# A change to a kernel

A Trainium2 kernel in Tile for eight cores. Each change is traced through the code before it is run; then its result is given, and at the end why.

## The inputs

From the reference program:

~~~python
D_MODEL = 2048
BATCH = 1
SEQ = 256
DEPTH = 1
CHUNK = 64
D_HGRN = D_MODEL // 2
HGRN_HEAD_DIM = 128
HGRN_HEADS = D_HGRN // HGRN_HEAD_DIM
D_POOL = D_MODEL - D_HGRN
POOL_WINDOWS = (2, 4, 8, 16)
N_POOL_GROUPS = len(POOL_WINDOWS)
POOL_GROUP_DIM = D_POOL // N_POOL_GROUPS
D_IN = 4 * D_HGRN + D_POOL
D_FF = 5632
RMS_EPS = 1e-6
kernel_name = "hymba_style_hgrn2_pool_macaron_block"
_drawn_inputs = setup_float32
def setup_float32(seed: int = 0) -> dict:
    key = jax.random.key(0)
    ks = jax.random.split(key, 20)
    n = jax.random.normal
    def gain(k, d):
        return 1.0 + 0.02 * n(k, (DEPTH, d), jnp.float32)
    return {
        "x": n(ks[0], (BATCH, SEQ, D_MODEL), jnp.float32),
        "ffn1_pre_g": gain(ks[1], D_MODEL),
        "ffn1_w_gate": n(ks[2], (DEPTH, D_MODEL, D_FF), jnp.float32) * D_MODEL ** -0.5,
        "ffn1_w_up": n(ks[3], (DEPTH, D_MODEL, D_FF), jnp.float32) * D_MODEL ** -0.5,
        "ffn1_w_down": n(ks[4], (DEPTH, D_FF, D_MODEL), jnp.float32) * D_FF ** -0.5,
        "ffn1_post_g": gain(ks[5], D_MODEL),
        "mix_pre_g": gain(ks[6], D_MODEL),
        "w_in": n(ks[7], (DEPTH, D_MODEL, D_IN), jnp.float32) * D_MODEL ** -0.5,
        "hgrn_lb_logits": n(ks[8], (DEPTH + 1, D_HGRN), jnp.float32),
        "hgrn_g_norm": gain(ks[9], HGRN_HEAD_DIM),
        "w_pool": n(ks[10], (DEPTH, N_POOL_GROUPS, POOL_GROUP_DIM, POOL_GROUP_DIM), jnp.float32) * POOL_GROUP_DIM ** -0.5,
        "pool_scale": gain(ks[11], D_POOL),
        "w_out": n(ks[12], (DEPTH, D_MODEL, D_MODEL), jnp.float32) * D_MODEL ** -0.5,
        "mix_post_g": gain(ks[13], D_MODEL),
        "ffn2_pre_g": gain(ks[14], D_MODEL),
        "ffn2_w_gate": n(ks[15], (DEPTH, D_MODEL, D_FF), jnp.float32) * D_MODEL ** -0.5,
        "ffn2_w_up": n(ks[16], (DEPTH, D_MODEL, D_FF), jnp.float32) * D_MODEL ** -0.5,
        "ffn2_w_down": n(ks[17], (DEPTH, D_FF, D_MODEL), jnp.float32) * D_FF ** -0.5,
        "ffn2_post_g": gain(ks[18], D_MODEL),
    }
def setup_float32(seed=0):
    import zlib
    import numpy as np
    out = dict(_drawn_inputs(seed))
    spreads = {}
    factors = {'ffn1_pre_g': 3.28,
     'ffn1_post_g': 4.731,
     'hgrn_g_norm': 24.148,
     'pool_scale': 18.369,
     'mix_post_g': 10.977,
     'ffn2_pre_g': 18.521,
     'ffn2_post_g': 35.168}
    for name, (base, spread) in spreads.items():
        noise = np.random.default_rng([zlib.crc32(name.encode()), seed]).standard_normal(out[name].shape)
        drawn = base * np.exp(spread * noise) if base else spread * noise
        out[name] = __import__('jax').numpy.asarray(drawn.astype(out[name].dtype))
    for name, factor in factors.items():
        out[name] = (out[name] * factor).astype(out[name].dtype)
    return out
def setup_inputs():
    return {k: jnp.asarray(v).astype(jnp.bfloat16) for k, v in setup_float32(0).items()}
~~~

## The kernel

This version passes the check below. Parts that the changes do not touch are left out, as marked.

~~~python
import numpy as np
import ml_dtypes
from contextlib import ExitStack
import concourse.tile as tile
import concourse.bass as bass
from concourse import mybir
BF = mybir.dt.bfloat16
F32 = mybir.dt.float32
ALU = mybir.AluOpType
ACT = mybir.ActivationFunctionType
ENG = mybir.EngineType
GROUPS = [list(range(8))]
EPS = 1e-6
# ... lines 14 to 27 left out
def _consts():
# ... lines 29 to 42 left out
    ones = (u // 8 == t // 8).astype(np.float32) / 2048.0
    pt = np.zeros((8, n, 3 * n), np.float32)
    for core in range(8):
        w = POOL_W[core // 2]
        ss = np.arange(2 * n)[:, None]
# ... lines 48 to 55 left out
class Sched:
    def __init__(self):
        self.free = dict(T=0.0, V=0.0, A=0.0, G=0.0, N=0.0)
        self.now = 0.0
# ... lines 60 to 63 left out
    def spawn(self, gen, prio, at=0.0):
        self.n += 1
        th = [gen, prio, self.n, None, at]
        self.step(th, None)
# ... lines 68 to 81 left out
    def set(self, key, t):
        self.flags[key] = t
        for th in self.parked.pop(key, ()):
            th[3], th[4] = "N", max(self.now, t)
            self.q.append(th)
    def run(self):
        while self.q:
            best = min(self.q, key=lambda th: (max(th[4], self.free[th[3]]), th[1], th[2]))
            self.q.remove(best)
            self.now = max(self.now, best[4], self.free[best[3]])
            self.step(best, self.now)
        assert not self.parked, list(self.parked)
def kernel(tc, ins, outs):
# ... lines 95 to 98 left out
    ones_d = nc.inline_tensor(ones_np, name="ones")
    pt_d = nc.inline_tensor(pt_np, name="pt")
    V, A, G, T, D = nc.vector, nc.scalar, nc.gpsimd, nc.tensor, nc.sync
    with ExitStack() as es:
        wp = es.enter_context(tc.tile_pool(name="w", bufs=1))
        sp = es.enter_context(tc.tile_pool(name="s", bufs=1))
        tp = es.enter_context(tc.tile_pool(name="t", bufs=2))
        px = tc.tile_pool(name="x", bufs=1)
        xp = px.__enter__()
        pp = es.enter_context(tc.tile_pool(name="ps", bufs=8, space=bass.MemoryType.PSUM))
        def bank(shape, dt=F32):
            return pp.tile(shape, dt, name="bank", tag="bank")
        pid = D.partition_id()
        gu = wp.tile([128, 16, 1408], BF, name="gu")
        wd = wp.tile([128, 6, 2048], BF, name="wd")
        win = wp.tile([128, 16, 768], BF, name="win")
        wo = wp.tile([128, 2, 2048], BF, name="wo")
        xb = [xp.tile([128, 2048], BF, name=f"xb{h}") for h in range(2)]
        cst = sp.tile([128, C_N], BF, name="cst")
# ... lines 118 to 124 stand in the diff
        gnb = sp.tile([128, 128], BF, name="gnb")
        psc = sp.tile([1, 128], BF, name="psc")
        ptm = sp.tile([128, 3, 128], BF, name="ptm")
        wpl = sp.tile([128, 2, 128], BF, name="wpl")
        paced = []
        def load(o, i, depth=None):
            ins_ = D.dma_start(out=o, in_=i)
# ... lines 132 to 139 left out
        def load_gu(n, k0, k1, depth=None):
            for k in range(k0, k1):
                for j, w in enumerate(("gate", "up")):
                    src = ins[f"ffn{n}_w_{w}"][0].rearrange("(k p) f -> p k f", p=128)
                    load(gu[:, k, j * 704 : (j + 1) * 704], src[:, k], depth)
        def load_wd(n, depth=None):
            src = ins[f"ffn{n}_w_down"][0]
            for c in range(2):
                for k in range(6):
                    p = 128 if k < 5 else 64
                    load(wd[0:p, k, c * 1024 : (c + 1) * 1024], src[k * 128 : k * 128 + p, c * 1024 : (c + 1) * 1024], depth)
        wv = ins["w_in"][0].rearrange("(k p) c -> p k c", p=128)
        grp = nc.s_assert_within(pid >> 1, 0, 3)
        def load_win(depth):
            for dst, sec in ((0, 1), (1, 0), (2, 2), (3, 3)):
                for k in range(0, 16, 4):
                    load(win[:, k : k + 4, dst * 128 : (dst + 1) * 128], wv[:, k : k + 4, bass.ds(pid * 128 + sec * 1024, 128)], depth)
            for k in range(0, 16, 4):
                load(win[:, k : k + 4, 512:768], wv[:, k : k + 4, bass.ds(grp * 256 + 4096, 256)], depth)
        def load_wo(depth):
            for c in range(2):
                for j in range(2):
                    load(wo[:, j, c * 1024 : (c + 1) * 1024], ins["w_out"][0][bass.ds(pid * 128 + j * 1024, 128), c * 1024 : (c + 1) * 1024], depth)
        load(cst[:, 0:128], cst_d[:, 0:128])
        load(gp16[:], ins["ffn1_pre_g"][0].rearrange("(k p) -> k p", p=128))
        for c in range(2):
            load(xb[0][:, c * 1024 : (c + 1) * 1024], ins["x"][0, 0:128, c * 1024 : (c + 1) * 1024])
# ... lines 167 to 173 stand in the diff
            load(xsb[:, h], xv[bass.ds(pid * 128 + h * 1024, 128), :])
        for i, nm in enumerate(("ffn1_post_g", "mix_pre_g", "mix_post_g", "ffn2_pre_g", "ffn2_post_g")):
            load(g5[:, i], ins[nm][0].rearrange("(b c) -> b c", b=8))
# ... lines 177 to 190 stand in the diff
        keys = [(kind, st, h) for st in range(3) for h in range(2) for kind in ("a", "g")]
        semof = dict(zip(keys, cc.sems))
        mhalf = sp.tile([128, 1], F32, name="mhalf")
        gall = sp.tile([128, 5, 256], BF, name="gall")
        ggx = sp.tile([128, 2, 256], F32, name="ggx")
        gT = sp.tile([128, 16], F32, name="gT")
        xT1 = [xp.tile([128, 16, 128], BF, name=f"xT1_{h}") for h in range(2)]
# ... lines 198 to 204 stand in the diff
        mix = {}
        S = Sched()
        LAT = 0.2
        def op(eng, ready, dur, fn):
            now = yield (eng, ready)
            fn()
            S.free[eng] = now + dur
            return now + dur + LAT
        def mm(n):
            return n / 1950.0
        def v1(n):
            return 0.075 + n * 1.04e-3
        def v2(n):
            return 0.075 + n * 0.52e-3
        def ac(n):
            return 0.09 + n * 0.83e-3
        def gp(n):
            return 0.12 + n * 2.0e-3
        def either(ready, n, fv, fa):
            if max(S.free["A"], ready) <= max(S.free["V"], ready):
                t = yield from op("A", ready, ac(n), fa)
            else:
                t = yield from op("V", ready, v1(n), fv)
            return t
        def copy_any(ready, n, o, i):
            t = yield from either(ready, n, lambda: V.tensor_copy(o, i), lambda: A.copy(o, i))
            return t
        def rms_pow(ready, ms_ap, scale, eps, r, n=1):
            v = tp.tile([128, n], F32, name=f"rv{n}")
            t = yield from op(
                "V", ready, v1(n), lambda: V.tensor_scalar(out=v[:], in0=ms_ap, scalar1=scale, scalar2=eps, op0=ALU.mult, op1=ALU.add)
            )
            m = mhalf[:] if n == 1 else mhalf[:].to_broadcast([128, n])
            t = yield from op("G", t, 0.45 + 2e-3 * n, lambda: G.tensor_tensor(out=r, in0=v[:], in1=m, op=ALU.pow))
            return t
# ... lines 240 to 242 left out
        def x_quad(h, q, ready):
            box = {}
            def f():
                box["ps"] = bank([128, 4, 128], BF)
                for j in range(4):
                    kt = q * 4 + j
                    T.transpose(box["ps"][:, j], xb[h][:, kt * 128 : (kt + 1) * 128], ident)
            t = yield from op("T", ready, 4 * mm(128), f)
            def fv():
                V.tensor_tensor(
                    out=xT1[h][:, q * 4 : q * 4 + 4],
                    in0=box["ps"][:],
                    in1=gT[:, q * 4 : q * 4 + 4].unsqueeze(2).to_broadcast([128, 4, 128]),
                    op=ALU.mult,
                )
            def fa():
                for j in range(4):
                    kt = q * 4 + j
                    A.activation(xT1[h][:, kt], box["ps"][:, j], ACT.Copy, scale=gT[:, kt : kt + 1])
            S.spawn(x_evac(h, q, t, fv, fa), h)
        def x_evac(h, q, t, fv, fa):
            if q % 2 == 0:
                t = yield from op("V", t, v1(512), fv)
            else:
                t = yield from op("A", t, 4 * ac(128), fa)
            S.set(("xT", h, q), t)
        def x_stats(h, ready):
            junk = xp.tile([128, 2048], BF, name="junk")
            ss = sp.tile([128, 1], F32, name=f"ss0{h}")
            t = yield from op("A", ready, ac(2048), lambda: A.activation(junk[:], xb[h][:], ACT.Square, accum_out=ss[:]))
            r = sp.tile([128, 1], F32, name=f"r0{h}")
            t = yield from rms_pow(t, ss[:], 1.0 / 2048, EPS, r[:])
            S.set(("r", 0, h), t)
            mix["r", 0, h] = r
        CW = (256, 256, 192)
        def ffn(st, h, lhs, k_major):
            banks = [None] * 3
            def gmm(k, c):
                if banks[c] is None:
                    banks[c] = bank([128, 512])
                w = CW[c]
                T.matmul(
                    banks[c][:, 0 : 2 * w].rearrange("p (a b) -> p a b", a=2),
                    lhsT=lhs(k),
                    rhs=gu[:, k].rearrange("p (a b) -> p a b", a=2)[:, :, c * 256 : c * 256 + w],
                    start=k == 0,
                    stop=k == 15,
# ... lines 290 to 296 stand in the diff
                    order = [(k, c) for k in range(16) for c in range(3)]
            seen = set()
            for k, c in order:
                if st == 0 and c == 0 and k % 4 == 0:
                    yield ("flag", ("xT", h, k // 4))
                t = yield from op("T", arr["gu", st, k], mm(2 * CW[c]), lambda: gmm(k, c))
                if k == 15:
                    S.spawn(h_chunk(st, h, c, banks[c], hT, t), h)
            S.set(("gu done", st, h), t)
            for c in range(3):
                yield ("flag", ("hT", st, h, c))
            y = tp.tile([128, 2048], BF, name="ysb")
            for c in range(4):
                box = {}
                def dmm(k):
                    if k == 0:
                        box["b"] = bank([128, 512])
                    T.matmul(box["b"][:], lhsT=hT[:, k], rhs=wd[:, k, c * 512 : (c + 1) * 512], start=k == 0, stop=k == 5)
                for k in range(6):
                    t = yield from op("T", arr["wd", st, c // 2], mm(512), lambda: dmm(k))
                S.spawn(evac(st, h, c, y, box["b"], t), h)
            for c in range(4):
                t = yield ("flag", ("y", st, h, c))
            yield from c_send(st, h, y)
        def evac(st, h, c, y, b, t):
            t = yield from copy_any(t, 512, y[:, c * 512 : (c + 1) * 512], b[:])
# ... lines 323 to 338 stand in the diff
                for j in range(2):
                    k = c * 2 + j
                    T.transpose(box["ps"][:, j], hh[h][:, k * 128 : (k + 1) * 128], ident)
            t = yield from op("T", t, 2 * mm(128), f)
            t = yield from copy_any(t, 256, hT[:, c * 2 : c * 2 + 2], box["ps"][:])
            S.set(("hT", st, h, c), t)
        def c_send(st, h, y):
            a = a2a[h]
            def f():
                inc = cc.remote_dma_broadcast_einops(
                    a[:], y[:].rearrange("p (b c) -> p b c", b=8), remote_sem=semof["a", st, h], rearrange="R (S p) b c -> S (p b) R c"
                )
                cc.wait_inc(semof["a", st, h], inc, acquire=[a[:]])
            t = yield from op("G", S.now, 0.1, f)
            S.spawn(chain(st, h, t + 2.6), h)
        def c_gather(st, h, o, i, t):
            def f():
                inc = cc.remote_dma_broadcast_einops(o, i, remote_sem=semof["g", st, h], repeat="R p f -> S p R f")
                cc.wait_inc(semof["g", st, h], inc, acquire=[o])
            t = yield from op("G", t, 0.1, f)
            return t + 2.6
        def chain(st, h, t):
            a, last, half = a2a[h], st == 2, st != 1
# ... lines 362 to 379 stand in the diff
            t = yield from rms_pow(t, box["b"][:], k, k * EPS, r[:])
            x1 = sp.tile([128, 256], BF if last else F32, name=f"x{st}_{h}")
            def fx():
                V.scalar_tensor_tensor(out=x1[:], in0=box["yg"][:], scalar=r[:], in1=xres[h], op0=ALU.mult, op1=ALU.add)
                xres[h] = x1[:]
# ... lines 385 to 501 stand in the diff
        def setup1(t):
            for i0, i1 in ((0, 2), (2, 4), (4, 5)):
                box = {}
                def f():
                    box["b"] = bank([128, (i1 - i0) * 256])
                    T.matmul(
                        box["b"][:], lhsT=cst[0:8, C_SEL : C_SEL + 128], rhs=g5[:, i0:i1].rearrange("p a b -> p (a b)"), start=True, stop=True
                    )
                t1 = yield from op("T", t, mm(512), f)
                yield from copy_any(t1, 512, gall[:, i0:i1].rearrange("p a b -> p (a b)"), box["b"][:])
            t1 = S.now
            for st in range(2):
                yield from op(
                    "V", t1, v1(256), lambda: V.tensor_tensor(out=ggx[:, st], in0=gall[:, 2 * st], in1=gall[:, 2 * st + 1], op=ALU.mult)
                )
            for h in range(2):
                S.spawn(make_xg(0, h, xsb[:, h], t1), 3)
            S.set("setup1", S.now + 1)
        def setup2(t):
            box = {}
            def f():
                box["l"] = bank([128, 2], BF)
                T.transpose(box["l"][:], lbl[:], ident[0:2, 0:2])
                box["p"] = bank([128, 1])
                T.matmul(box["p"][:], lhsT=psc[:], rhs=cst[0:1, C_SEL : C_SEL + 1], start=True, stop=True)
            t = yield from op("T", t, 0.2, f)
            l = sp.tile([128, 2], F32, name="l")
            d = sp.tile([128, 1], F32, name="ld")
            B = sp.tile([128, 1], F32, name="Bc")
            Ac = sp.tile([128, 1], F32, name="Ac")
            nB = sp.tile([128, 1], F32, name="nB")
            pscT = sp.tile([128, 1], F32, name="pscT")
            def f1():
                V.tensor_copy(l[:], box["l"][:])
                V.tensor_copy(pscT[:], box["p"][:])
                V.tensor_tensor(out=d[:], in0=l[:, 0:1], in1=l[:, 1:2], op=ALU.subtract)
            t = yield from op("V", t, 0.4, f1)
            t = yield from op("A", t, 0.2, lambda: A.activation(d[:], d[:], ACT.Tanh, scale=0.5))
            def f2():
                V.tensor_scalar(out=B[:], in0=d[:], scalar1=-0.25, scalar2=0.25, op0=ALU.mult, op1=ALU.add)
                V.tensor_scalar(out=Ac[:], in0=d[:], scalar1=0.25, scalar2=0.75, op0=ALU.mult, op1=ALU.add)
                V.tensor_scalar(out=nB[:], in0=d[:], scalar1=0.25, scalar2=-0.25, op0=ALU.mult, op1=ALU.add)
            t = yield from op("V", t, 0.4, f2)
            mix.update(A=Ac, B=B, nB=nB, psc=pscT)
            S.set("setup2", t)
        def mt(shape, dt, name):
            return mix["pool"].tile(shape, dt, name=name)
        def proj(h, o, n, token_major, t):
            lhs = lhs_ag(h)
            box = {}
            def f(k):
                if k == 0:
                    box["b"] = bank([128, n])
                w = win[:, k, o : o + n]
                if token_major:
                    T.matmul(box["b"][:], lhsT=lhs(k), rhs=w, start=k == 0, stop=k == 15)
                else:
                    T.matmul(box["b"][:], lhsT=w, rhs=lhs(k), start=k == 0, stop=k == 15)
            for k in range(0, 16, 2):
# ... lines 561 to 571 stand in the diff
                "A", t, ac(128), lambda: A.activation(kT[:], th[:], ACT.Identity, scale=mix["nB"][:], bias=mix["B"][:])
            )
            t = yield from op(
                "V",
                t,
                v1(128),
                lambda: V.tensor_scalar(out=P[:], in0=th[:], scalar1=mix["B"][:], scalar2=mix["A"][:], op0=ALU.mult, op1=ALU.add),
            )
            mix["kT", h] = kT
# ... lines 581 to 587 stand in the diff
                m = 1 << lv
                def sides(ap):
                    w = ap.rearrange("p (b s m) -> p b s m", s=2, m=m)
                    return w[:, :, 0], w[:, :, 1]
                Pl, Pr = sides(P[:])
                Sl, Sr = sides(Sx[:])
                kl, _ = sides(kT[:])
                _, qr = sides(qT[:])
                xkl, _ = sides(xk[h][:, lv])
                _, xqr = sides(xq[h][:, lv])
                nb = 64 // m
                def f():
                    if lv == 0:
                        V.tensor_copy(xkl, kl)
                    else:
                        V.tensor_tensor(out=xkl, in0=Sl, in1=kl, op=ALU.mult)
                    V.tensor_tensor(out=xqr, in0=Pr, in1=qr, op=ALU.mult)
                    V.tensor_tensor(out=Sl, in0=Sl, in1=Pr[:, :, m - 1 : m].to_broadcast([128, nb, m]), op=ALU.mult)
                    V.tensor_tensor(out=Pr, in0=Pr, in1=Pl[:, :, m - 1 : m].to_broadcast([128, nb, m]), op=ALU.mult)
                t = yield from op("V", t - LAT, 0.67, f)
            if h == 1:
                t = yield from op("V", t - LAT, v1(128), lambda: V.tensor_tensor(out=xq[h][:, 7], in0=P[:], in1=qT[:], op=ALU.mult))
            S.set(("prod", h), t)
            if h == 0:
                yield from m_state(h, t)
        def m_state(h, t):
            kl = mt([128, 128], BF, "kl")
            t = yield from op("G", t, 0.38, lambda: G.tensor_tensor(out=kl[:], in0=mix["Sx", h][:], in1=mix["kT", h][:], op=ALU.mult))
            box = {}
            def f():
                box["b"] = bank([128, 128], BF)
                T.transpose(box["b"][:], kl[:], ident)
            t = yield from op("T", t, mm(128), f)
            klt = mt([128, 128], BF, "klt")
            t = yield from op("A", t, ac(128), lambda: A.copy(klt[:], box["b"][:]))
            yield ("flag", ("v", h))
            def f2():
                box["c"] = bank([128, 128])
                T.matmul(box["c"][:], lhsT=klt[:], rhs=mix["v", h][:], start=True, stop=True)
            t = yield from op("T", t, mm(128), f2)
            stt = sp.tile([128, 128], BF, name="state")
            t = yield from op("A", t, ac(128), lambda: A.copy(stt[:], box["c"][:]))
# ... lines 630 to 651 stand in the diff
                yield ("flag", ("u", 0))
            box = {}
            def f1():
                box["p"] = bank([128, 2, 128])
                for c in range(2):
                    T.matmul(box["p"][:, c], lhsT=u[:, c * 128 : (c + 1) * 128], rhs=ptm[:, h], start=True, stop=h == 0)
                    if h == 1:
                        T.matmul(box["p"][:, c], lhsT=mix["u", 0][:, c * 128 : (c + 1) * 128], rhs=ptm[:, 2], start=False, stop=True)
            t = yield from op("T", t, (2 + 2 * h) * mm(128), f1)
            pl = mt([128, 2, 128], BF, "pl")
            t = yield from op("A", t, ac(256), lambda: A.copy(pl[:], box["p"][:]))
            def f2():
                box["y"] = bank([128, 128])
                for c in range(2):
                    T.matmul(box["y"][:], lhsT=wpl[:, c], rhs=pl[:, c], start=c == 0, stop=c == 1)
            t = yield from op("T", t, 2 * mm(128), f2)
            oT = mix["oT", h]
            t = yield from op("A", t, ac(128), lambda: A.activation(oT[:, 1], box["y"][:], ACT.Copy, scale=mix["psc"][:]))
            S.set(("pool", h), t)
        def mixer(h):
            yield ("flag", "mpool")
            yield ("flag", "setup2")
            t = yield ("flag", ("ag", 0, h))
            mix["Sx", h] = Sx = mt([128, 128], F32, "Sx")
            mix["oT", h] = oT = mt([128, 2, 128], BF, "oT")
            yield from op("G", t - 2, 0.3, lambda: G.memset(Sx[:], 1.0))
            fb, t1 = yield from proj(h, 0, 128, False, t)
            S.spawn(m_prod(h, fb, t1), 2 + h)
            qb, t1 = yield from proj(h, 128, 128, False, t)
            mix["qb", h] = qb
            S.set(("qb", h), t1)
            vb, t1 = yield from proj(h, 256, 256, True, t)
            S.spawn(m_vg(h, vb, t1), h)
            ub, t1 = yield from proj(h, 512, 256, True, t)
# ... lines 686 to 690 left out
            for j in (0, 1):
                box = {}
                def f():
                    box["g"] = bank([128, 4, 128])
                    for i in range(4):
                        lv = j * 4 + i
                        if lv < 7:
                            T.matmul(box["g"][:, i], lhsT=xk[h][:, lv], rhs=xq[h][:, lv], start=True, stop=True)
                        else:
                            T.matmul(box["g"][:, i], lhsT=mix["kT", h][:], rhs=mix["qT", h][:], start=True, stop=True)
                t1 = yield from op("T", t, 4 * mm(128), f)
# ... lines 702 to 723 left out
            for j in range(2):
                t = yield from op("T", tt[j], 5 * mm(128), lambda: fo(j))
            ob = box["o"]
            junk = mt([128, 128], BF, "jo")
            sso = mt([128, 1], F32, "sso")
            t = yield from op("A", t, ac(128) + 0.1, lambda: A.activation(junk[:], ob[:], ACT.Square, accum_out=sso[:]))
            ro = sp.tile([128, 1], F32, name=f"ro{h}")
            t = yield from rms_pow(t, sso[:], 1.0 / 128, EPS, ro[:])
            yr = mt([128, 128], BF, "yr")
            yield ("flag", ("gs", h))
            t = yield from op(
                "V",
                t,
                v1(128),
                lambda: V.scalar_tensor_tensor(out=yr[:], in0=ob[:], scalar=ro[:], in1=mix["gs", h][:], op0=ALU.mult, op1=ALU.mult),
            )
            def ft():
                box["t"] = bank([128, 128], BF)
                T.transpose(box["t"][:], yr[:], ident)
            t = yield from op("T", t, mm(128), ft)
            t = yield from op("V", t, v1(128), lambda: V.tensor_copy(oT[:, 0], box["t"][:]))
            yield ("flag", ("pool", h))
            t = max(t, S.now)
            y = tp.tile([128, 2048], BF, name="ysb")
            for c in range(4):
                def fw(j):
                    if j == 1:
                        box["w"] = bank([128, 512])
                    T.matmul(box["w"][:], lhsT=oT[:, j], rhs=wo[:, j, c * 512 : (c + 1) * 512], start=j == 1, stop=j == 0)
                for j in (1, 0):
                    t1 = yield from op("T", max(t, arr["wo"]), mm(512), lambda: fw(j))
                S.spawn(evac(1, h, c, y, box["w"], t1), h)
            for c in range(4):
                yield ("flag", ("y", 1, h, c))
# ... lines 758 to 778 stand in the diff
            arr["gu", 2, k] = 60.0 + 1.092 * k
        for c in range(2):
            arr["wd", 0, c] = 29.3 + 4.37 * c
            arr["wd", 2, c] = 78.0 + 4.4 * c
# ... lines 783 to 785 left out
        with tc.manual_schedule(engines={ENG.PE, ENG.DVE, ENG.Activation, ENG.Pool, ENG.SP}):
            setup0()
            S.free["T"] = 3.5
            S.spawn(x_prep(0, (4.95, 5.8)), 0)
            S.spawn(x_prep(1, (11.7, 11.7)), 1)
            S.spawn(x_stats(0, 8.5), 2)
            S.spawn(x_stats(1, 13.5), 2)
            S.spawn(setup1(37.0), 1)
            S.spawn(setup2(38.0), 3)
            for h in range(2):
                S.spawn(half_thread(h), h)
                S.spawn(store(h), 3)
            S.spawn(late_loads(), 2)
            S.run()
~~~

## The check

Each version is built for the chip and then run in the instruction-level simulator with its race detector on. The run must end, and the outputs must be finite and agree with the reference within bounds. A version can fail by a data race, a semaphore race, a deadlock, NaN or inf, wrong values, a read of memory that it has not written, or a refusal by the build. The simulator fills memory that was never written with NaN and refuses most reads of bytes that still belong to an earlier tile. Tile gives a tile its slot at its first write; tiles of one tag take their slots in the order in which the code first writes them, while other ready work may be reordered; a deadlock over slots is found when the kernel is built.

## Change 1, to the kernel above

~~~diff
--- before.py
+++ after.py
@@ -118,7 +118,6 @@
         ident = cst[:, 0:128]
         gp16 = sp.tile([16, 128], BF, name="gp16")
         ones = sp.tile([128, 128], F32, name="ones")
-        onef = sp.tile([128, 128], BF, name="onef")
         g5 = sp.tile([8, 5, 256], BF, name="g5")
         xsb = sp.tile([128, 2, 256], BF, name="xsb")
         lbl = sp.tile([2, 128], BF, name="lbl")
@@ -167,7 +166,7 @@
         load_gu(1, 0, 4)
         load(xb[1][:], ins["x"][0, 128:256])
         load_gu(1, 4, 16)
-        load_wd(1, 6)
+        load_wd(1, 4)
         load(ones[:], ones_d[:, :])
         xv = ins["x"][0].rearrange("t (b c) -> (t b) c", b=8)
         for h in range(2):
@@ -177,14 +176,13 @@
         load(cst[:, 128:], cst_d[:, 128:])
         load(lbl[:], ins["hgrn_lb_logits"][:, :])
         load(psc[:], ins["pool_scale"][:, :])
-        load_win(6)
+        load_win(3)
         load(gnb[:], ins["hgrn_g_norm"][:].partition_broadcast(128))
         load(ptm[:].rearrange("p a b -> p (a b)"), pt_d[:, :, :].rearrange("g p c -> (g p) c")[bass.ds(pid * 128, 128), :])
         load(wpl[:], ins["w_pool"][0, 0].rearrange("(j p) d -> p j d", p=128))
-        load_wo(6)
+        load_wo(3)
         a2a = [sp.tile([128, 8, 256], BF, name=f"a2a{h}") for h in range(2)]
-        ag = [sp.tile([128, 8, 16, 18], BF, name=f"ag{h}") for h in range(2)]
-        fin = [g[:].rearrange("p r t j -> p r (t j)")[:, :, 0:256] for g in ag]
+        ag = [sp.tile([128, 8, 256], BF, name=f"ag{h}") for h in range(2)]
         cc = es.enter_context(
             tc.collective(replica_groups=GROUPS, shared_outs=[t[:] for t in a2a + ag], sems=12)
         )
@@ -198,7 +196,7 @@
         xk = [sp.tile([128, 7, 128], BF, name=f"xk{h}") for h in range(2)]
         xq = [sp.tile([128, 8, 128], BF, name=f"xq{h}") for h in range(2)]
         hh = [sp.tile([128, 768], BF, name=f"hh{h}") for h in range(2)]
-        msg = [sp.tile([128, 16, 18], BF, name=f"msg{h}") for h in range(2)]
+        stt4 = [sp.tile([128, 2, 4], F32, name=f"stt4{h}") for h in range(2)]
         warm = sp.tile([128, 512], BF, name="warm")
         xres = [xsb[:, 0], xsb[:, 1]]
         xg = [None, None]
@@ -290,7 +288,9 @@
                 )
             hT = tp.tile([128, 6, 128], BF, name="hT")
             if st == 0:
-                order = [(k, c) for k in range(16) for c in range(3)]
+                kk = 16 if k_major else 8
+                order = [(k, c) for k in range(kk) for c in range(3)]
+                order += [(k, c) for c in range(3) for k in range(kk, 16)]
             else:
                 order = [(k, c) for c in range(3) for k in range(16)]
                 if k_major:
@@ -323,16 +323,24 @@
             S.set(("y", st, h, c), t)
         def h_chunk(st, h, c, b, hT, t):
             w, o = CW[c], c * 256
-            yield ("flag", ("r", st, h))
-            r = mix["r", st, h]
             sg = tp.tile([128, 256], BF, name="sg")
-            t = yield from op("A", t, ac(w), lambda: A.activation(sg[:, 0:w], b[:, 0:w], ACT.Silu, scale=r[:]))
-            t = yield from op(
-                "V",
-                t,
-                v1(w),
-                lambda: V.scalar_tensor_tensor(out=hh[h][:, o : o + w], in0=b[:, w : 2 * w], scalar=r[:], in1=sg[:, 0:w], op0=ALU.mult, op1=ALU.mult),
-            )
+            if st == 0:
+                yield ("flag", ("r", st, h))
+                r = mix["r", st, h]
+                t = yield from op("A", t, ac(w), lambda: A.activation(sg[:, 0:w], b[:, 0:w], ACT.Silu, scale=r[:]))
+                t = yield from op(
+                    "V",
+                    t,
+                    v1(w) + 0.06,
+                    lambda: V.scalar_tensor_tensor(
+                        out=hh[h][:, o : o + w], in0=b[:, w : 2 * w], scalar=r[:], in1=sg[:, 0:w], op0=ALU.mult, op1=ALU.mult
+                    ),
+                )
+            else:
+                t = yield from op("A", t, ac(w), lambda: A.activation(sg[:, 0:w], b[:, 0:w], ACT.Silu))
+                t = yield from op(
+                    "V", t, v1(w), lambda: V.tensor_tensor(out=hh[h][:, o : o + w], in0=b[:, w : 2 * w], in1=sg[:, 0:w], op=ALU.mult)
+                )
             box = {}
             def f():
                 box["ps"] = bank([128, 2, 128], BF)
@@ -362,18 +370,18 @@
             s1 = tp.tile([128, 4, 256], BF, name="s1")
             t = yield from op("V", t, v2(1024), lambda: V.tensor_tensor(out=s1[:], in0=a[:, 0:4], in1=a[:, 4:8], op=ALU.add))
             s2 = tp.tile([128, 2, 256], BF, name="s2")
-            t = yield from op("V", t, v2(512), lambda: V.tensor_tensor(out=s2[:], in0=s1[:, 0:2], in1=s1[:, 2:4], op=ALU.add))
+            t = yield from op("V", t - 0.05, v2(512), lambda: V.tensor_tensor(out=s2[:], in0=s1[:, 0:2], in1=s1[:, 2:4], op=ALU.add))
             s3 = tp.tile([128, 256], F32, name="s3")
-            t3 = yield from op("V", t, v1(256), lambda: V.tensor_tensor(out=s3[:], in0=s2[:, 0], in1=s2[:, 1], op=ALU.add))
+            t3 = yield from op("V", t - 0.05, v1(256), lambda: V.tensor_tensor(out=s3[:], in0=s2[:, 0], in1=s2[:, 1], op=ALU.add))
             junk = tp.tile([128, 256], BF, name="jk")
-            ss = tp.tile([128, 1], F32, name="ssy")
-            t = yield from op("A", t3, ac(256) + 0.1, lambda: A.activation(junk[:], s3[:], ACT.Square, accum_out=ss[:]))
+            s4 = stt4[h][:, st % 2]
+            t = yield from op("A", t3, ac(256) + 0.1, lambda: A.activation(junk[:], s3[:], ACT.Square, accum_out=s4[:, 0:1]))
             box = {}
             yield ("flag", "setup1")
-            S.spawn(chain_side(st, h, s3, t3, box), h)
+            S.spawn(chain_side(st, h, s3, t3, box, s4), h)
             def f():
                 box["b"] = bank([128, 1])
-                T.matmul(box["b"][:], lhsT=ones[:], rhs=ss[:], start=True, stop=True)
+                T.matmul(box["b"][:], lhsT=ones[:], rhs=s4[:, 0:1], start=True, stop=True)
             t = yield from op("T", t, 0.1, f)
             k = 4.0 if half else 1.0
             r = sp.tile([128, 1], F32, name=f"ry{st}{h}")
@@ -385,117 +393,105 @@
             yield ("flag", ("side", st, h))
             if last:
                 t = yield from op("V", t, v1(256), fx)
-                t = yield from c_gather(st, h, fin[h], x1[:], t)
+                t = yield from c_gather(st, h, ag[h][:], x1[:], t)
                 S.set(("out", h), t)
                 return
-            xn = tp.tile([128, 256], BF, name="xn")
-            yield ("flag", ("xg", st, h))
+            w = sp.tile([128, 3], F32, name=f"w{h}")
+            def fw():
+                m = box["m"]
+                V.scalar_tensor_tensor(out=w[:, 0:1], in0=m[:, 1:2], scalar=r[:], in1=m[:, 0:1], op0=ALU.mult, op1=ALU.add)
+                V.scalar_tensor_tensor(out=w[:, 1:2], in0=w[:, 0:1], scalar=r[:], in1=m[:, 2:3], op0=ALU.mult, op1=ALU.add)
+            t = yield from op("V", max(t, S.now), 0.33, fw)
+            r1 = sp.tile([128, 1], F32, name=f"rx{st}{h}")
+            v = tp.tile([128, 1], F32, name="rv1")
             t = yield from op(
                 "V",
-                t,
+                t - LAT,
+                0.07,
+                lambda: V.tensor_scalar(out=v[:], in0=w[:, 1:2], scalar1=0.0, scalar2=EPS, op0=ALU.max, op1=ALU.add),
+            )
+            tg = yield from op("G", t, 0.5, lambda: G.tensor_tensor(out=r1[:], in0=v[:], in1=mhalf[:], op=ALU.pow))
+            xp_ = tp.tile([128, 256], F32, name="xpre")
+            yield ("flag", ("xg", st, h))
+            yield from op(
+                "V",
+                t - LAT,
                 v1(256),
-                lambda: V.scalar_tensor_tensor(out=xn[:], in0=box["yg2"][:], scalar=r[:], in1=xg[h][:], op0=ALU.mult, op1=ALU.add),
-            )
-            S.spawn(chain_x1(st, h, fx, x1, t), h)
+                lambda: V.scalar_tensor_tensor(out=xp_[:], in0=box["yg2"][:], scalar=r[:], in1=xg[h][:], op0=ALU.mult, op1=ALU.add),
+            )
+            xn = tp.tile([128, 256], BF, name="xn")
+            t = yield from op(
+                "V", tg, 0.2, lambda: V.tensor_scalar(out=xn[:], in0=xp_[:], scalar1=r1[:], scalar2=None, op0=ALU.mult)
+            )
             def ft():
                 box["ps"] = bank([128, 2, 128], BF)
                 for ct in range(2):
                     T.transpose(box["ps"][:, ct], xn[:, ct * 128 : (ct + 1) * 128], ident)
             t = yield from op("T", t, 2 * mm(128), ft)
-            m = msg[h]
+            m = tp.tile([128, 16, 2, 8], BF, name="m")
             t = yield from op(
                 "V",
                 t,
-                v1(128),
-                lambda: V.tensor_copy(
-                    m[:, :, 0:16].rearrange("p t (c b) -> p c t b", c=2), box["ps"][:].rearrange("p c (t b) -> p c t b", b=8)
+                0.2,
+                lambda: V.tensor_copy(m[:].rearrange("p t c b -> p c t b"), box["ps"][:].rearrange("p c (t b) -> p c t b", b=8)),
+            )
+            t = yield from c_gather(st, h, ag[h][:], m[:].rearrange("p t c b -> p (t c b)"), t)
+            S.set(("ag", st, h), t)
+            t = S.now + 0.5
+            t = yield from op("V", t, v1(256), fx)
+            if st == 0:
+                yield from make_xg(1, h, x1[:], t)
+        def chain_side(st, h, s3, t, box, s4):
+            box["yg"] = yg = tp.tile([128, 256], F32, name="yg")
+            t = yield from op("V", t, v1(256), lambda: V.tensor_tensor(out=yg[:], in0=s3[:], in1=gall[:, 2 * st], op=ALU.mult))
+            if st == 2:
+                S.set(("side", st, h), t)
+                return
+            junk = tp.tile([128, 256], BF, name="jk")
+            junk2 = tp.tile([128, 256], BF, name="jk2")
+            ta = yield from op("A", t, ac(256) + 0.1, lambda: A.activation(junk[:], yg[:], ACT.Square, accum_out=s4[:, 2:3]))
+            xr = xres[h]
+            tv = yield from op(
+                "V",
+                t,
+                v1(256) + 0.1,
+                lambda: V.scalar_tensor_tensor(
+                    out=junk2[:], in0=yg[:], scalar=2.0, in1=xr, op0=ALU.mult, op1=ALU.mult, accum_out=s4[:, 1:2]
                 ),
             )
-            yield ("flag", ("ssx", st, h))
-            t = yield from c_gather(st, h, ag[h][:].rearrange("p r t j -> p r (t j)"), m[:].rearrange("p t j -> p (t j)"), max(t, S.now))
-            S.set(("ag", st, h), t)
-            yield from rstat(st, h, t)
-        def chain_side(st, h, s3, t, box):
-            box["yg"] = tp.tile([128, 256], F32, name="yg")
-            if st < 2:
-                box["yg2"] = tp.tile([128, 256], F32, name="yg2")
-                yield from op("V", t, v1(256), lambda: V.tensor_tensor(out=box["yg2"][:], in0=s3[:], in1=ggx[:, st], op=ALU.mult))
-            t = yield from op("V", t, v1(256), lambda: V.tensor_tensor(out=box["yg"][:], in0=s3[:], in1=gall[:, 2 * st], op=ALU.mult))
-            S.set(("side", st, h), t)
-        def chain_x1(st, h, fx, x1, t):
-            t = yield from op("V", t - LAT, v1(256), fx)
-            junk = tp.tile([128, 256], BF, name="jk2")
-            ss = tp.tile([128, 1], F32, name="ssx")
-            t1 = yield from op("A", t, ac(256) + 0.1, lambda: A.activation(junk[:], x1[:], ACT.Square, accum_out=ss[:]))
-            hi, lo = msg[h][:, 0, 16:17], msg[h][:, 0, 17:18]
+            yield ("flag", ("xg", st, h))
             def f():
-                V.tensor_copy(hi, ss[:])
-                V.tensor_tensor(out=lo, in0=ss[:], in1=hi, op=ALU.subtract)
-            t1 = yield from op("V", t1, 0.27, f)
-            S.set(("ssx", st, h), t1)
-            if st == 0:
-                yield from make_xg(1, h, x1[:], t + 3)
+                box["m"] = bank([128, 3])
+                T.matmul(box["m"][:], lhsT=ones[:], rhs=s4[:, 1:4], start=True, stop=True)
+            tm = yield from op("T", max(ta, tv), 0.1, f)
+            box["yg2"] = tp.tile([128, 256], F32, name="yg2")
+            t = yield from op("V", tv - LAT, v1(256), lambda: V.tensor_tensor(out=box["yg2"][:], in0=s3[:], in1=ggx[:, st], op=ALU.mult))
+            S.set(("side", st, h), max(t, tm))
         def make_xg(st, h, x, t):
             w = sp.tile([128, 256], F32, name=f"xg{h}")
+            junk = tp.tile([128, 256], BF, name="jk3")
+            yield from op(
+                "A", t, ac(256) + 0.1, lambda: A.activation(junk[:], x, ACT.Square, accum_out=stt4[h][:, st % 2, 3:4])
+            )
             t = yield from op("G", t, gp(256), lambda: G.tensor_tensor(out=w[:], in0=x, in1=gall[:, 2 * st + 1], op=ALU.mult))
             xg[h] = w
             S.set(("xg", st, h), t)
-        def rstat(st, h, t):
-            g = tp.tile([128, 2, 8, 16], BF, name="gst")
-            src = ag[h][:].rearrange("p r t j -> p r (t j)")[:, :, 16:18]
-            msk = ones[:].rearrange("p (t b) -> p t b", b=8)[:, :, 0]
-            def f():
-                for i in range(2):
-                    V.tensor_tensor(
-                        out=g[:, i],
-                        in0=msk.unsqueeze(1).to_broadcast([128, 8, 16]),
-                        in1=src[:, :, i : i + 1].to_broadcast([128, 8, 16]),
-                        op=ALU.mult,
-                    )
-            t = yield from op("V", t, 2 * v1(128), f)
-            box = {}
-            def fm():
-                box["b"] = bank([128, 1])
-                for i in range(2):
-                    T.matmul(box["b"][:], lhsT=g[:, i].rearrange("p r t -> p (r t)"), rhs=onef[:, 0:1], start=i == 0, stop=i == 1)
-            t = yield from op("T", t, 0.1, fm)
-            r = sp.tile([128, 1], F32, name=f"rx{st}{h}")
-            t = yield from rms_pow(t, box["b"][:], 1.0, EPS, r[:])
-            mix["r", st + 1, h] = r
-            S.set(("r", st + 1, h), t)
-            if st == 0:
-                d = tp.tile([128, 2, 128], BF, name="rdg")
-                def fd():
-                    V.tensor_scalar(out=d[:, 0], in0=ident, scalar1=r[:], scalar2=None, op0=ALU.mult)
-                    V.scalar_tensor_tensor(out=d[:, 1], in0=ident, scalar=r[:], in1=d[:, 0], op0=ALU.mult, op1=ALU.subtract)
-                t = yield from op("V", t, 0.45, fd)
-                def fr():
-                    box["r"] = bank([128, 128])
-                    for i in range(2):
-                        T.matmul(box["r"][:], lhsT=onef[:], rhs=d[:, i], start=i == 0, stop=i == 1)
-                t = yield from op("T", t, 2 * mm(128), fr)
-                rr = sp.tile([128, 128], F32, name=f"rr{h}")
-                t = yield from op("A", t, ac(128), lambda: A.copy(rr[:], box["r"][:]))
-                mix["rr", h] = rr
-                S.set(("rr", h), t)
         def lhs_ag(h):
             def f(k):
                 b, ct = k // 2, k % 2
-                return ag[h][:].rearrange("p r t j -> p (r t) j")[:, :, ct * 8 + b]
+                return ag[h][:].rearrange("p r (t j) -> p (r t) j", j=16)[:, :, ct * 8 + b]
             return f
         def setup0():
             V.memset(warm[:], 0.0)
             V.memset(mhalf[:], -0.5)
             wb = bank([128, 512])
-            for _ in range(7):
+            for _ in range(10):
                 T.matmul(wb[:], lhsT=warm[:, 0:128], rhs=warm[:], start=True, stop=True)
-            G.memset(onef[:], 1.0)
             G.memset(wd[64:128, 5, :], 0.0)
             for h in range(2):
                 G.memset(hh[h][:, 704:768], 0.0)
                 G.memset(xk[h][:], 0.0)
                 G.memset(xq[h][:], 0.0)
-                G.memset(msg[h][:], 0.0)
             gps = bank([128, 16], BF)
             T.transpose(gps[:], gp16[:], ident[0:16, 0:16])
             V.tensor_copy(gT[:], gps[:])
@@ -561,11 +557,8 @@
                 t2 = yield from op("T", max(t, arr["win", o]), 2 * mm(n), lambda: (f(k), f(k + 1)))
             return box["b"], t2
         def m_prod(h, fb, t):
-            yield ("flag", ("rr", h))
-            rr = mix["rr", h][:]
             th = mt([128, 128], F32, "th")
-            t = yield from op("V", t, v1(128), lambda: V.tensor_tensor(out=th[:], in0=fb[:], in1=rr, op=ALU.mult))
-            t = yield from op("A", t, ac(128), lambda: A.activation(th[:], th[:], ACT.Tanh, scale=0.5))
+            t = yield from op("A", t, ac(128), lambda: A.activation(th[:], fb[:], ACT.Tanh, scale=0.5))
             P = mt([128, 128], F32, "P")
             kT = mt([128, 128], BF, "kT")
             yield from op(
@@ -581,7 +574,7 @@
             yield ("flag", ("qb", h))
             qb = mix["qb", h]
             qT = mt([128, 128], BF, "qT")
-            t = yield from op("V", max(t, S.now), v1(128), lambda: V.tensor_tensor(out=qT[:], in0=qb[:], in1=rr, op=ALU.mult))
+            t = yield from op("A", max(t - 0.2, S.now), ac(128), lambda: A.copy(qT[:], qb[:]))
             mix["qT", h] = qT
             Sx = mix["Sx", h]
             for lv in range(7):
@@ -630,22 +623,18 @@
             mix["state"] = stt
             S.set("state", t)
         def m_vg(h, b, t):
-            yield ("flag", ("r", 1, h))
-            r = mix["r", 1, h]
             v = mt([128, 128], BF, "v")
-            t1 = yield from op("A", t, ac(128), lambda: A.activation(v[:], b[:, 0:128], ACT.Copy, scale=r[:]))
+            t1 = yield from op("A", t, ac(128), lambda: A.copy(v[:], b[:, 0:128]))
             mix["v", h] = v
             S.set(("v", h), t1)
             gs = mt([128, 128], F32, "gs")
-            t1 = yield from op("A", t, ac(128), lambda: A.activation(gs[:], b[:, 128:256], ACT.Silu, scale=r[:]))
+            t1 = yield from op("A", t, ac(128), lambda: A.activation(gs[:], b[:, 128:256], ACT.Silu))
             t1 = yield from op("G", t1, gp(128), lambda: G.tensor_tensor(out=gs[:], in0=gs[:], in1=gnb[:], op=ALU.mult))
             mix["gs", h] = gs
             S.set(("gs", h), t1)
         def m_pool(h, b, t):
             u = sp.tile([128, 256], BF, name=f"u{h}")
-            yield ("flag", ("r", 1, h))
-            r = mix["r", 1, h]
-            t = yield from op("A", t, ac(256), lambda: A.activation(u[:], b[:], ACT.Copy, scale=r[:]))
+            t = yield from op("A", t, ac(256), lambda: A.copy(u[:], b[:]))
             mix["u", h] = u
             S.set(("u", h), t)
             if h == 1:
@@ -758,21 +747,21 @@
             yield from c_send(1, h, y)
         def late_loads():
             yield ("flag", ("gu done", 0, 1))
-            load_gu(2, 0, 16, 6)
+            load_gu(2, 0, 16, 4)
             px.__exit__(None, None, None)
             mix["pool"] = es.enter_context(tc.tile_pool(name="m", bufs=2, reuse_waits="tile"))
             S.set("mpool", S.now)
             yield ("flag", ("y", 0, 1, 3))
-            load_wd(2, 6)
+            load_wd(2, 3)
         def half_thread(h):
-            yield from ffn(0, h, lambda k: xT1[h][:, k], True)
+            yield from ffn(0, h, lambda k: xT1[h][:, k], h == 0)
             yield from mixer(h)
             yield ("flag", ("ag", 1, h))
             yield from ffn(2, h, lhs_ag(h), h == 0)
         def store(h):
             yield ("flag", ("out", h))
             ov = out[0, h * 128 : (h + 1) * 128].rearrange("(r t) (b c) -> (t b) r c", r=8, b=8)
-            D.dma_start(out=ov, in_=fin[h])
+            D.dma_start(out=ov, in_=ag[h][:])
         arr = {}
         for k in range(16):
             arr["gu", 0, k] = 6.9 + 1.092 * k + (1.6 if k >= 4 else 0)
~~~

### Trace

1. Hunks in order.
 - `onef` goes.
 - The pacing depths of `load_wd`, `load_win`, `load_wo` shrink.
 - `ag[h]` becomes [128, 8, 256] and `fin` goes.
 - `msg` is replaced by `stt4[h]`, [128, 2, 4] F32.
 - The st 0 order for `k_major` False becomes 8 k-tiles interleaved, then per c.
 - `h_chunk` scales by `r` only at st 0.
 - `chain` puts its sum in `s4[:, 0:1]`, predicts the next mean square through `w`, `v`, `r1`, and sends a normalised `xn` as tile `m`.
 - `chain_side` makes two sums and a [128, 3] bank. `make_xg` makes a third sum.
 - `chain_x1` and `rstat` go.
 - `lhs_ag` uses step 16, and there are ten warm matmuls.
 - `m_prod`, `m_vg`, `m_pool` drop `rr` and `r`.
 - `late_loads` depths, `half_thread`'s flag and `store`'s source change.

2. Removed names: does a printed line still wait for them? The flags `("r", 1, h)`, `("r", 2, h)`, `("rr", h)`, `("ssx", st, h)` were set in removed blocks. Their waits in `m_vg`, `m_pool`, `m_prod`, `chain` and `h_chunk` are removed, or guarded by `if st == 0:`. `("r", 0, h)` is still set in `x_stats`. The `onef` users `rstat` and the memset are both gone. Lines 686-690 and 702-723 are left out and cannot be read.

3. FFN order for h = 1, st 0: `kk` = 8. Trips are (0,0), (0,1), (0,2) up to (7,2), then (8,0) to (15,0), (8,1) to (15,1), (8,2) to (15,2). Each (k,c) occurs once, 48 in all. Each bank opens at k = 0 with `start`, closes at k = 15, and `h_chunk` spawns there. The three groups have separate banks, so no `first_mm` clears another group's bits. The flag waits at c = 0, k = 0, 4, 8, 12 precede every use of those quads by c = 1 and 2. `banks[c]` is set when passed.

4. The algebra. `ones` holds 1/2048 within each block of eight partitions, so `m` is a token mean over 2048 features.
 - `s4[:, 1:2]` is the sum of 2·yg·x, `s4[:, 2:3]` of yg², `s4[:, 3:4]` of x².
 - `fw` forms w0 = m1·r + m0 and w1 = w0·r + m2, which is mean((x + r·yg)²).
 - Then `xpre` = yg2·r + xg with ggx = post·pre gain, and `xn` = xpre·r1, the fully normalised input.

 At st 0 the half factor sits in `r` through k = 4, and `fx` uses the same `r`. So dropping the later scales in `h_chunk`, `m_vg` and the projections is consistent, and `Tanh` keeps `scale=0.5`.

5. Who writes s4 before `rhs=s4[:, 1:4]`? Column 2 is written by the ACT op `ta`, column 1 by the Vector op `tv`, both issued in `chain_side` before the matmul. Column 3 is written by `make_xg`, issued before its GpSimd op and before `S.set(("xg", st, h), t)`, on which `chain_side` waits. For st 1, `make_xg(1, ...)` runs in `chain(0)` and uses slot 1. For st 2 slot 0 is reused, only column 0, and Tile orders that write after the earlier reads. No unwritten column is read. `w[:, 2:3]` is never written, and no printed line reads it.

6. Does `fx` still get the right residual? `xr = xres[h]` is taken at generator time, before `fx` of the same stage replaces it. `fx` is now emitted after the gather; `make_xg(1, h, x1[:], t)` follows it. At st 2, `yg` exists before the early return sets `side`.

7. Operands of `fw`: `m = box["m"]` is a PSUM bank. The first instruction has `in0=m[:, 1:2]` and `in1=m[:, 0:1]`, two tensor inputs from PSUM. The Trainium skill's PSUM page allows one, says a second is read as zeros and that no error is reported. The second instruction has only `m[:, 2:3]` there. Does zero for m0 reach the result? m0 is twice the mean of yg·x. With random weights, y and x are nearly uncorrelated over 2048 features, about 0.022 per token.
 - At st 0: |r·yg| near 2.37, so the cross term is about 0.1 against 1 + 5.6, under 2 percent of the mean square and under 1 percent of `r1`.
 - At st 1: post gain about 11 against x of about 2.6, giving about 1.2 against 127, half a percent in `r1`.

 Either deviation is one factor per token. The FFN and mixer outputs are normalised again by `ry`, which cancels most of such a factor, and the residual path uses `x1`, not `xn`. So even silent zeros give small deviations. The printed lines do not show whether the build rejects the form.

8. Other operands. The `scalar_tensor_tensor` with `accum_out` takes SBUF tensors and an F32 accumulator. `tensor_scalar` with `max`, then `add`, reads SBUF. The `pow` on GpSimd has both inputs in SBUF. The `m` copy reads bf16 PSUM and writes SBUF with three free dims. `A.copy(qT[:], qb[:])` reads PSUM on ACT. All start at partition 0, so no quadrants differ.

9. Layout of `ag`. The source tile flattens (t c b) to 256. `lhs_ag` splits 256 into t = 16 by j = 16 and picks j = ct·8 + b: for k = 0 j = 0, k = 7 j = 11, k = 15 j = 15. The merge (r t) is legal since r steps 256 = 16·16. The last gather sends `x1`, [128, 256], into the same shape, and `store` reads [128, 8, 256], matching `(t b) r c`.

10. Cross-core reuse. A peer sends the st 1 gather after it has every a2a st 1 block, which each core sends after its mixer projections read `ag`. An a2a rewrite follows a gather that derives from every core's `s1`. The dependence of `m` on `xn`, `yg2`, `s3` and `s1` keeps that order.

11. Slots. Tag `yg` has two slots: the third first write, chain (1,0), needs `fx` of (0,0), issued earlier on Vector. `yg` of (1,1) needs `fx` of (0,1), issued directly after its gather, before mixer 1 starts. `rv1` shares shape and tag with `rms_pow`. `w0` and `w1` have their st 0 readers issued long before st 1. `box["m"]` is freed by `fw`, which needs only the [128, 1] matmul, spaced by few banks. SBUF: removed are `onef`, part of `ag`, `msg`, `gst`, `rdg`, `rr`; added are `xpre`, `m`, `jk3` and small tiles, so there is no visible growth.

12. Pacing depths: lines 132-139 are left out, so the mechanism is unseen; only the numbers fall.

13. Weighing. The riskiest new access is `in1=m[:, 0:1]` beside `in0=m[:, 1:2]`. A refusal would be met first; silent zeros would be damped by `ry` as in step 7. Other accesses close, the s4 read through the `xg` flag. The forecast is a pass, with a refusal over that operand pair as the main alternative.

Verdict before the run: it passes the check (chance of passing: 69 in 100).

### Result

The version was refused by the build.

~~~text
ValueError: I-634: both tensor inputs of this Vector instruction are in PSUM, and the engine takes the second as zeros. Copy one of them to SBUF first
I-634 was traced at kernel.py:477
~~~

## Trying a fix

Step 7 found the operand pair: I-634 refuses the first instruction of `fw`, with `in0=m[:, 1:2]` and `in1=m[:, 0:1]` both in the PSUM bank `box["m"]`. The message's 477 is kernel.py's own numbering: counted from the hunk headers it would be `xg[h] = w`, no instruction. No other printed Vector instruction has two PSUM tensor inputs.

~~~diff
--- before.py
+++ after.py
@@ -400,5 +400,6 @@
             def fw():
                 m = box["m"]
-                V.scalar_tensor_tensor(out=w[:, 0:1], in0=m[:, 1:2], scalar=r[:], in1=m[:, 0:1], op0=ALU.mult, op1=ALU.add)
+                V.tensor_copy(w[:, 2:3], m[:, 0:1])
+                V.scalar_tensor_tensor(out=w[:, 0:1], in0=m[:, 1:2], scalar=r[:], in1=w[:, 2:3], op0=ALU.mult, op1=ALU.add)
                 V.scalar_tensor_tensor(out=w[:, 1:2], in0=w[:, 0:1], scalar=r[:], in1=m[:, 2:3], op0=ALU.mult, op1=ALU.add)
             t = yield from op("V", max(t, S.now), 0.33, fw)
~~~

The copy puts the cross term in the unused third column of `w`, in SBUF, so both instructions of `fw` have one PSUM tensor input and the full formula is computed. No tile or byte is added, and Tile orders the copy before its reader. The bank is still released by `fw`. What remains is a fault that the refusal hid, in slots, SBUF space or cross-core order; steps 5, 10 and 11 found none. Chance of passing: 83 in 100.

The patched version passed the check.

The run confirms that the pair in `fw` was the only refusal and that the rest of change 1 passes with it mended; on a chip the patched version was not run. The patch cures the fault: the program now adds the real cross term. It gives up no part of the change, only puts a third Vector instruction into `fw`, whose modelled 0.33 stays as it was. The printed lines show no other place to mend.

## Why change 1 failed

The deciding rule is on the Trainium skill's PSUM page: a VectorE instruction may take at most one tensor input from PSUM, and pointer scalars such as `r` do not count. Before the change, the Vector instructions in the printed part of `chain` and `chain_side` combined SBUF tiles, and `rms_pow` and the copy of the transposed `xn` each read a bank as their only tensor input.

On a chip. The build refuses this version, so no program exists and nothing reaches a chip.

The trace in hindsight. Step 7 found the very pair and cited the rule. Its remark "The printed lines do not show whether the build rejects the form" is true, but that is no ground to expect the build to accept it. It spent its effort on how small the error from a zeroed m0 would be, and the false step is 13, which turned an established breach of a hardware rule into a pass. The check as stated includes a refusal by the build; a plain breach visible in the operands should have outweighed a guess that the form would be let through and its error damped. The damping estimate itself was rough, and no run tested it.

Step 9's indices are right: for k = 7, b = 3 and ct = 1, so j = 11, and k = 15 gives 15. Step 5's remark that `w[:, 2:3]` is never written pointed at the spare column that the patch uses. Step 11's "no visible growth" was not added up, but the patched version, which adds no tile, passed. Step 10 argues only the st 1 gather into `ag`; the last gather is ordered in the same way, since a peer sends it only after it has every core's a2a block of st 2, which comes after that core's reads of `ag` in `ffn(2, ...)`. Step 8 cleared the other operands and did not contradict the result.

To carry over. When a change gives a Vector instruction two tensor inputs, check the memory of each, pointer scalars aside; two from PSUM, whether from one bank or from two, break a stated rule (the page excepts only the inputs of the MATCH_VALUE_LOAD + FIND_INDEX_8 and MATCH_VALUE_LOAD + MATCH_REPLACE_8 pairs) and call for a forecast of failure, however small the numerical effect looks.
